# A change to a kernel

A Trainium2 kernel in raw Bass. Each change is traced through the code before it is run; then its result is given, and at the end why.

## The inputs

From the reference program:

~~~python
D_MODEL = 1024
BATCH = 1
SEQ = 512
DEPTH = 2
GRID_W = 64
CTX_LEN = 256
N_MIXERS = 4
HEAD_DIM = 64
ATTN_SCALE = HEAD_DIM ** -0.5
ROPE_THETA = 10000.0
NORM_EPS = 1e-6
Q_BLOCK = 128
N_MOD = 6
DA_HEADS = D_MODEL // (2 * HEAD_DIM)
NA_HEADS = D_MODEL // HEAD_DIM
NA_ROWS_MAX = 8
NA_COLS = 16
LRU_WIDTH = D_MODEL
LRU_BLOCK = 256
LRU_BLOCKS = LRU_WIDTH // LRU_BLOCK
LRU_CONV = 4
LRU_C = 8.0
GQA_Q_HEADS = D_MODEL // HEAD_DIM
GQA_KV_HEADS = GQA_Q_HEADS // 4
D_FF = 4 * D_MODEL
N_META = 16
BLOCK = 128
WINDOW = 128
RET_HEADS = 8
RET_QK_DIM = D_MODEL // 16
RET_V_DIM = D_MODEL // 8
ATT_Q_HEADS = 8
ATT_KV_HEADS = 2
ATT_GROUP = ATT_Q_HEADS // ATT_KV_HEADS
ATT_HEAD_DIM = D_MODEL // 16
ROPE_DIM = ATT_HEAD_DIM // 4
ROPE_THETA_2 = 500000.0
XPOS_THETA = 10000.0
D_FF_2 = 4 * D_MODEL
EPS = 1e-6
NEG_INF = -1e30
RET_QK = RET_HEADS * RET_QK_DIM
RET_V = RET_HEADS * RET_V_DIM
ATT_Q = ATT_Q_HEADS * ATT_HEAD_DIM
ATT_KV = ATT_KV_HEADS * ATT_HEAD_DIM
def setup_inputs(seed=0):
    out = dict(first_inputs(seed))
    for name, value in second_inputs(seed + 1).items():
        if name != "x":
            out[name + "_2"] = value
    return out
def setup_inputs(seed=0):
    import zlib
    import numpy as np
    out = dict(_drawn_inputs(seed))
    spreads = {}
    factors = {'norm1_g': 7.991,
     'a_q_norm_g': 8.0,
     'a_k_norm_g': 8.0,
     'a_lambda_q1': 4.96,
     'a_lambda_k1': 7.683,
     'a_lambda_q2': 4.882,
     'a_lambda_k2': 6.884,
     'a_subln_g': 3.7,
     'b_q_norm_g': 8.0,
     'b_k_norm_g': 8.0,
     'b_rpb': 23.563,
     'norm_mix_post_2': 7.536,
     'norm_ff_pre_2': 2.99,
     'norm_ff_post_2': 9.009,
     'attn_sink_2': 8.0}
    for name, (base, spread) in spreads.items():
        noise = np.random.default_rng([zlib.crc32(name.encode()), seed]).standard_normal(out[name].shape)
        drawn = base * np.exp(spread * noise) if base else spread * noise
        out[name] = jnp.asarray(drawn.astype(out[name].dtype))
    for name, factor in factors.items():
        out[name] = (out[name] * factor).astype(out[name].dtype)
    return out
~~~

## The kernel

This version passes the check below. Parts that the changes do not touch are left out, as marked.

~~~python
import itertools
from contextlib import ExitStack
import numpy as np
import concourse.bass as bass
from concourse import mybir
F32 = mybir.dt.float32
F32R = mybir.dt.float32r
ALU = mybir.AluOpType
ACT = mybir.ActivationFunctionType
AX = mybir.AxisListType.X
P = 128
D = 1024
KT = D // P
N_LAT, N_CTX, N_META = 512, 256, 16
N_ALL = N_LAT + N_CTX
N_HYB = N_META + N_LAT
# ... lines 17 to 20 left out
NEG = -1e30
LAM_INIT = 0.8 - 0.6 * float(np.exp(-0.3 * 0))
# ... lines 23 to 32 left out
N_VEC = _at
# ... lines 34 to 53 left out
    def then_inc(self, sem, value):
        return self
    def wait_ge(self, sem, value):
        return self
    def matmul(self, *a, **k):
        return self
    transpose = activation = tensor_tensor = tensor_scalar = scalar_tensor_tensor = matmul
    tensor_reduce = tensor_copy = reciprocal = memset = bn_stats = bn_aggr = dma_start = matmul
class Signals:
    def __init__(self, new):
        self.new, self.sems, self.count, self.place, self.newest = new, {}, {}, {}, {}
    def begin(self):
        self.count, self.newest = {}, {}
    def tick(self, sem, *events, by=1):
        if sem not in self.sems:
            self.sems[sem] = self.new("s_" + sem)
        self.count[sem] = self.count.get(sem, 0) + by
        here = (self.sems[sem], self.count[sem])
        self.newest[sem.split("_")[0]] = here
        for event in events:
            self.place[event] = here
        return self.sems[sem], by
    def at(self, *event):
        return self.place.get(event, (None, 0))
    def note(self, engine, *event):
        if engine in self.newest:
            self.place[event] = self.newest[engine]
# ... lines 81 to 83 left out
    def wait_ge(self, sem, value):
        if value > self.passed.get(id(sem), 0):
            self.passed[id(sem)] = value
            self.engine.wait_ge(sem, value)
# ... lines 88 to 124 left out
def run(pieces):
    for _ in pieces:
        pass
# ... lines 128 to 152 left out
def cost_T(tok, kt=KT):
# ... lines 154 to 159 left out
def program(nc, t):
    stack = ExitStack()
    with stack:
        base = nc.sbuf_base + (-nc.sbuf_base) % 64
        limit = nc.sbuf_top
        def sb(name, shape, dt, offset):
            size = int(np.prod(shape[1:])) * 4
            assert base + offset + size <= limit, (name, base + offset + size - limit)
            return nc.alloc_sbuf_tensor_at(name, shape, dt, offset=base + offset)
        CH = KT * P * 4
        N_RAW, N_SPLIT, LOOK = 3, 3, 2
# ... lines 171 to 173 left out
        o_h = o_x + KT * (N_META + N_ALL) * 4
        HB = KT * N_ALL * 4
        o_r = o_h + 2 * HB
# ... lines 177 to 183 left out
        X = sb("residual", [P, KT, N_META + N_ALL], F32, o_x)
        SCR = sb("scratch", [P, 6, N_ALL], F32, o_scr)
# ... lines 186 to 190 left out
        SHARED = con("shape_constants", t["con_shared"].shape[1])
        VEC = con("vectors", N_VEC)
        ident, perm_axial = SHARED[:, 0:128], SHARED[:, 128:256]
        col_in, col_out = SHARED[:, 256:320], SHARED[:, 320:384]
        ones, pair_ones, quarters = SHARED[:, 384:385], SHARED[:, 385:387], SHARED[:, 387:389]
        near = con("modulation_or_window_mask", 3 * P)[:, :]
        CS = near[:, 0:8 * 32]
        csp = CS.rearrange("p (k s) -> p k s", s=32)
        ROWS = [near[:, 8 * 32:8 * 32 + P], con("mod_rows", P)[:, :]]
        MOD = [con(f"mod{i}", 96) for i in range(2)]
        GS = con("gain_scale", 16)
        LOGD = con("log_decay", 32)
        LAMN = con("neg_lambda", 1)
        SUBG = con("subln_gain", 1)
# ... lines 205 to 210 left out
        SMALL = con("small", 32)
# ... lines 212 to 214 left out
        def vec(name, j=0, n=1):
            return VEC[:, VEC_COLS[name] + j:VEC_COLS[name] + j + n]
# ... lines 217 to 222 left out
        H_HI = sb("h_hi", [P, KT, N_ALL], F32R, o_h)
        H_LO = sb("h_lo", [P, KT, N_ALL], F32R, o_h + HB)
# ... lines 225 to 236 left out
        SQH = SCR[:, 4:6, :]
# ... lines 238 to 264 left out
        near_meta = near_meta[0:N_META]
        W_S = SCR[:, :, :].rearrange("p a b -> p (a b)")
        S_ = [W_S[:, 416 * i:416 * i + 416] for i in range(2)]
        P_ = [W_S[:, 832 + 416 * i:832 + 416 * i + 416] for i in range(2)]
        PT = [W_S[:, 1664 + 512 * i:1664 + 512 * i + 512] for i in range(2)]
# ... lines 270 to 275 stand in the diff
        ALL, LAT, HYBRID = Tokens(N_ALL), Tokens(N_LAT), Tokens(N_HYB)
        ROW_TILES = [(N_META + P * i, P) for i in range(4)] + [(0, N_META)]
        DIFF = [(hh, qt) for hh in range(2) for qt in range(6)]
# ... lines 279 to 295 left out
        def segments(n):
            return [(0, N_LAT, 0)] + ([(N_LAT, n, 1)] if n > N_LAT else [])
        def x_all(k, n):
            return X[:, k, N_META:N_META + n]
        def x_hyb(k):
            return X[:, k, 0:N_HYB]
        def mod(layer, v, k, s):
            j = 2 * (KT * v + k) + s
            return MOD[layer][:, j:j + 1]
# ... lines 305 to 307 left out
        order, number, split_slot, done_with, pair_of = [], {}, {}, {}, {}
        def tensor_program(e):
# ... lines 310 to 319 left out
            def take(job):
                turn[0] += 1
                assert len(taken) < 3
                while turn[0] % 3 in taken:
                    turn[0] += 1
                p = turn[0] % 3
                if holder[p] is not None:
                    e.wait_ge(*at("free", holder[p]))
                holder[p] = job
                taken.add(p)
                pair_of[job] = p
                return PAIR[p]
            def close(job):
                taken.discard(pair_of[job])
# ... lines 334 to 365 left out
            def product_N(job, key, xhi, xlo, tiles, ready):
# ... lines 367 to 372 left out
                for t_, (lo, c, to) in enumerate(tiles):
                    for k in range(KT):
# ... lines 375 to 377 left out
                        for i, (a, b) in enumerate(((h, xhi), (h, xlo), (l, xhi))):
                            m = e.matmul(view[0:c, to:to + P], b[:, k, lo:lo + c], a[:, k, :],
                                         start=(k == 0 and i == 0), stop=(k == KT - 1 and i == 2))
                    if t_ == len(tiles) - 1:
                        m.then_inc(*tick("pe_product", ("prod", job)))
                        done_with[n] = ("prod", job)
                    yield 24 * 2 * P * COL
                close(job)
            def row_statistics(norm, tok):
                e.wait_ge(*at("sum", norm, KT - 1))
                stat_bank(("stat", norm))
                for i, (lo, n) in enumerate(tok.tiles):
                    m = e.matmul(STAT[0:n, i:i + 1], SCR[:, 5, lo:lo + n], ones,
                                 start=(i == 0), stop=True, skip_group_check=True)
                m.then_inc(*tick("pe_row", ("stat", norm)))
                job = ("bc", norm)
                view = take(job)
                e.wait_ge(*at("ri", norm))
                for i, (lo, n) in enumerate(tok.tiles):
                    m = e.matmul(view[:, lo:lo + n], spread(RI[0:n, i:i + 1], P), ident[0:n, 0:n],
                                 start=True, stop=True)
                m.then_inc(*tick("pe_row", ("bc", norm)))
                close(job)
            def normed(norm):
                return lambda k: (("hh", norm, k), ("hl", norm, k))
            def modulation(layer, m_from, m_to):
                for m0 in range(m_from, m_to, 2):
                    job = ("mod", layer, m0)
                    view = take(job)
                    for i in range(2):
                        n = weight((f"w_mod{layer}", m0 + i), split=False)
                        w = raw[n % N_RAW]
                        e.wait_ge(*at("raw", n))
                        e.wait_ge(*at("cs"))
# ... lines 412 to 414 left out
                        m.then_inc(*tick("pe_mod", ("modp", layer, m0 + i)))
                        done_with[n] = ("modp", layer, m0 + i)
                        yield 0.7
                    for i in range(2):
                        e.wait_ge(*at("rows", layer, m0 + i))
                        e.matmul(view[:, 512 * i + 256:512 * i + 258], ROWS[i][:, :], quarters, start=True,
# ... lines 421 to 426 stand in the diff
                def finish(hh, kind):
                    x = QK[b][:, 2 * kind + hh, 0:tok[kind].n]
                    sq = SQH[:, (2 * hh + kind) % 2, 0:tok[kind].n]
# ... lines 430 to 585 left out
            def mlp(name, xhi, xlo, hid, tok, w1, w2, ready, side=()):
# ... lines 587 to 592 left out
                    for m in range(KT):
                        run(product_T(("w2", name, q, m), (w2, KT * q + m), hid[0], hid[1], tok,
                                      lambda k: (("mh", name, q, k), ("ml", name, q, k))))
                        next(side, None)
# ... lines 597 to 603 stand in the diff
                mlp(("mlp", layer), H_HI, H_LO, HID, tok, f"w_mlp1_{layer}", f"w_mlp2_{layer}",
                    normed(("n2", layer)), side2)
            def rotate(job, x, perm, copied):
                view = take(job)
                e.wait_ge(*copied)
                e.wait_ge(*at("tables"))
                for lo, hi, to in HYBRID.spans:
# ... lines 611 to 613 left out
            def hybrid_layer(layer):
# ... lines 615 to 700 left out
                def turn_weights(i):
# ... lines 702 to 708 left out
                    e.transpose(view[0:N_META, 384:384 + nq], Pr[:, 1:17], ident[0:nq, 0:nq]).then_inc(
# ... lines 710 to 743 left out
                note("pe", "fence", "mixo", layer, "pe")
                for m_ in range(KT):
                    run(product_T(("mixo", layer, m_), (f"w_mix_o{layer}", m_), U_HI, U_LO, HYBRID,
                                  lambda k: (("xh", layer, k), ("xl", layer, k))))
                row_statistics(("mix", layer), HYBRID)
                row_statistics(("ff", layer), HYBRID)
                note("pe", "fence", "ff", layer, "pe")
# ... lines 751 to 758 stand in the diff
            note("pe", "fence", "hybrid", "pe")
            for layer in range(2):
                hybrid_layer(layer)
            note("pe", "all", "pe")
        def scalar_program(e):
            split_to = [0]
            def split_ahead(job_weight):
                i, ahead, n = job_weight, LOOK, job_weight
                while ahead and i + 1 < len(order) and i + 1 < n + N_RAW:
                    i += 1
                    ahead -= order[i][1]
                while split_to[0] <= i and split_to[0] < len(order):
                    n = split_to[0]
                    split_to[0] += 1
                    if order[n][1]:
                        s = split_slot[n]
                        kt = source(order[n][0]).shape[1] // P
                        e.wait_ge(*at("raw", n))
                        if s >= N_SPLIT:
                            e.wait_ge(*at(*done_with[by_slot[s - N_SPLIT]]))
                        e.activation(whi[s % N_SPLIT][:, 0:kt, :], raw[n % N_RAW][:, 0:kt, :], ACT.Copy).then_inc(
                            *tick("act_split", ("hi", n)))
# ... lines 781 to 789 left out
            def view_of(job):
                return PAIR[pair_of[job]] if job in pair_of else PAIR[0]
            def fence(*name):
                note("act", "fence", *name, "act")
                for other in OTHERS:
                    e.wait_ge(*at("fence", *name, other))
            def square(norm, before, k, x, done):
                n = x.shape[-1]
                e.wait_ge(*done)
                if k == 0:
                    e.wait_ge(*at("stat", before))
                    e.activation(SCR[:, 5, 0:n], x, ACT.Square).then_inc(*tick("act_norm", ("sq", norm, 0)))
                else:
                    e.wait_ge(*(at("sum", norm, k - 1) if k > 1 else at("sum", before, KT - 1)))
                    e.activation(SCR[:, 4, 0:n], x, ACT.Square).then_inc(*tick("act_norm", ("sq", norm, k)))
            def normalise(norm, shift_of, segs, hhi):
                n = segs[-1][1]
                for k in range(KT):
                    tmp = SCR[:, k % 2, 0:n]
                    e.wait_ge(*at("nt", norm, k))
                    for a, b, s in segs:
                        if shift_of is None:
                            m = e.activation(hhi[:, k, a:b], tmp[:, a:b], ACT.Copy)
# ... lines 813 to 818 stand in the diff
                    for i in range(2):
                        if order:
                            split_ahead(number[f"w_mod{layer}", m0 + i])
                        e.wait_ge(*at("modp", layer, m0 + i))
                        e.wait_ge(*(at("modq", layer, m0 + i - 2) if m0 else at("modq", layer - 1, 46 + i)))
                        e.activation(ROWS[i][:, :], view[:, 512 * i:512 * i + P], ACT.Copy).then_inc(
                            *tick("act_mod", ("rows", layer, m0 + i)))
                        yield 0.7
                    yield 0.2
            def project_heads(layer, g, w):
# ... lines 829 to 832 left out
                for hh in range(2):
                    for kind in range(2):
# ... lines 835 to 841 left out
                        e.activation(QK[b][:, 2 * kind + hh, 0:n], view[:, 0:n], ACT.Copy,
                                     scale=vec(gains[kind])).then_inc(*tick("act_proj", ("xq", layer, g, hh, kind)))
                        e.wait_ge(*(at("hst", layer, g, hh - 1, kind) if hh else
                                    at("hst", layer, g - 1, 1, kind) if g else at("stat", ("n1", layer))))
                        e.activation(SQH[:, (2 * hh + kind) % 2, 0:n], view[:, 0:n], ACT.Square).then_inc(
# ... lines 847 to 850 left out
                for hh in range(2):
# ... lines 852 to 854 left out
                    e.activation(V[b][:, :, P * hh:P * hh + P],
                                 view_of(job)[:, 0:N_ALL].rearrange("p (j c) -> p j c", c=P), ACT.Copy).then_inc(
# ... lines 857 to 982 left out
            def mlp(name, hid, tok, w1, w2, finish, side=()):
                side = iter(side)
                n = tok.n
                for q in range(4):
                    for m in range(KT):
# ... lines 988 to 993 left out
                        e.activation(tok.sbuf(SCR[:, j, 0:n]), tok.psum(view_of(job)), ACT.Relu).then_inc(
# ... lines 995 to 997 left out
                        e.activation(hid[0][:, m, 0:n], SCR[:, 2 + j, 0:n], ACT.Copy).then_inc(
# ... lines 999 to 1001 left out
                        run(product_T((w2, KT * q + m), tok))
                        finish(q, m)
                        next(side, None)
# ... lines 1005 to 1011 stand in the diff
                fence("mlp", layer)
                def finish(q, m):
                    if q == 3 and layer == 0:
                        square(("n1", 1), ("n2", 0), m, x_all(m, tok.n), at("xm", layer, q, m))
                mlp(("mlp", layer), HID, tok, f"w_mlp1_{layer}", f"w_mlp2_{layer}", finish, side2)
            def hybrid_layer(layer):
# ... lines 1018 to 1020 left out
                def ret_project(g):
                    b = g % 2
                    for kind, dst, sc in ((0, RQ, SCALE), (1, RK, 1.0)):
# ... lines 1024 to 1028 left out
                        e.activation(HYBRID.sbuf(dst[:, b, :]), HYBRID.psum(view_of(job)), ACT.Copy, scale=sc).then_inc(
                            *tick("act_proj", ("rx", layer, g, kind), ("free", job)))
                    for hh in range(2):
# ... lines 1032 to 1037 left out
                        e.activation(RV[b][0:N_META, 4, cols], view_of(job)[0:N_META, 512:640], ACT.Copy).then_inc(
# ... lines 1039 to 1147 left out
                for m_ in range(KT):
                    e.activation(OR_HI[:, m_, :], OR[:, m_, :], ACT.Copy).then_inc(*tick("act_split", ("rh", layer, m_)))
                for m_ in range(4):
                    e.activation(OA_HI[:, m_, :], OA[:, m_, :], ACT.Copy).then_inc(*tick("act_split", ("ah", layer, m_)))
                for m_ in range(KT):
                    j = m_ % 2
                    for part, gate, wo, kt in ((0, 30 + m_, (f"w_ret_o{layer}", m_), KT),
# ... lines 1155 to 1160 left out
                        e.activation(HYBRID.sbuf(TMP[:, 2 * part + j, :]), HYBRID.psum(view_of(job)),
                                     ACT.Sigmoid).then_inc(*tick("act_mix", ("gsig", layer, m_, part), ("free", job)))
                        run(product_T(wo, HYBRID, kt))
                fence("mixo", layer)
                for k in range(KT):
                    e.activation(U_HI[:, k, :], OR[:, k, :], ACT.Copy).then_inc(*tick("act_split", ("xh", layer, k)))
                for m_ in range(KT):
# ... lines 1168 to 1170 left out
                    e.activation(HYBRID.sbuf(MO[:, m_, :]), HYBRID.psum(view_of(job)), ACT.Copy).then_inc(
# ... lines 1172 to 1178 left out
                def finish(q, m):
                    if q == 0:
                        job = ("w2", ("ffn", layer), q, m)
                        e.wait_ge(*at("prod", job))
                        e.activation(HYBRID.sbuf(OR[:, m, :]), HYBRID.psum(view_of(job)), ACT.Copy).then_inc(
                            *tick("act_mlp", ("ffx", layer, 0, m), ("free", job)))
                    if q == 3:
                        square(("post", layer), ("ff", layer), m, OR[:, m, :], at("ffx", layer, 3, m))
                mlp(("ffn", layer), HYB_HID, HYBRID, f"w_ff1_{layer}", f"w_ff2_{layer}", finish)
# ... lines 1188 to 1213 stand in the diff
        NORMS = [("n1", 0), ("n2", 0), ("n1", 1), ("n2", 1)]
        NORMS += [(name, i) for i in range(2) for name in ("pre", "mix", "ff", "post")]
        norm_before = dict(zip(NORMS, [("none", 0)] + NORMS))
        def vector_program(e):
            split_to = [0]
            def split_ahead(n):
                i, ahead, last = n, LOOK, n + N_RAW
                while ahead and i + 1 < len(order) and i + 1 < last:
                    i += 1
                    ahead -= order[i][1]
                while split_to[0] <= i and split_to[0] < len(order):
                    n = split_to[0]
                    split_to[0] += 1
                    if order[n][1]:
                        s = split_slot[n] % N_SPLIT
                        kt = source(order[n][0]).shape[1] // P
                        e.wait_ge(*at("hi", n))
                        e.tensor_tensor(wlo[s][:, 0:kt, :], raw[n % N_RAW][:, 0:kt, :],
                                        whi[s][:, 0:kt, :].bitcast(F32), ALU.subtract).then_inc(
                            *tick("dve_split", ("lo", n)))
# ... lines 1234 to 1239 left out
            def view_of(job):
                return PAIR[pair_of[job]]
            def fence(*name):
                note("dve", "fence", *name, "dve")
                for other in OTHERS:
                    e.wait_ge(*at("fence", *name, other))
            def mean_square(norm, tok):
                tiles = len(tok.tiles)
                last = tok.tiles[-1][1]
                full = tiles if last == P else tiles - 1
                e.wait_ge(*at("cs0"))
                e.wait_ge(*at("stat", norm))
                e.wait_ge(*at("ri", norm_before[norm]))
                m = e.tensor_scalar(RS[:, 0:full], STAT[:, 0:full], 1.0 / D, EPS, ALU.mult, ALU.add)
                if full < tiles:
                    m = e.tensor_scalar(RS[0:last, full:tiles], STAT[0:last, full:tiles], 1.0 / D, EPS,
                                        ALU.mult, ALU.add)
                m.then_inc(*tick("dve_norm", ("rs", norm), ("free", ("stat", norm))))
            def normalise(norm, x_of, gain_of, shift_of, segs, hhi, hlo):
                n = segs[-1][1]
                view = view_of(("bc", norm))
                def low(k):
                    tmp = SCR[:, k % 2, 0:n]
                    if shift_of is None and k % 2:
                        return
                    e.wait_ge(*at("hh", norm, k))
                    for a, b, s in segs:
                        if shift_of is None:
                            m = e.tensor_tensor(hlo[:, k, a:b], tmp[:, a:b], hhi[:, k, a:b].bitcast(F32), ALU.subtract)
                        else:
                            m = e.scalar_tensor_tensor(
                                out=hlo[:, k, a:b], in0=tmp[:, a:b], scalar=shift_of(k, s),
                                in1=hhi[:, k, a:b].bitcast(F32), op0=ALU.add, op1=ALU.subtract)
                    m.then_inc(*tick("dve_norm", ("hl", norm, k)))
                e.wait_ge(*at("bc", norm))
                for k in range(KT):
                    tmp = SCR[:, k % 2, 0:n]
                    if k > 1:
                        e.wait_ge(*at("hl", norm, k - 2))
# ... lines 1279 to 1282 left out
                    m.then_inc(*tick("dve_norm", ("nt", norm, k), ("free", ("bc", norm))))
# ... lines 1284 to 1286 left out
            def modulation(layer, m_from, m_to):
                for m0 in range(m_from, m_to, 2):
                    view = view_of(("mod", layer, m0))
                    for i in range(2):
                        split_ahead(number[f"w_mod{layer}", m0 + i])
                        yield 0.7
                    for i in range(2):
                        m, c = m0 + i, 512 * i + 256
                        e.wait_ge(*at("modq", layer, m))
                        e.tensor_scalar(MOD[layer][:, 2 * m:2 * m + 2], view[:, c:c + 2],
# ... lines 1297 to 1302 stand in the diff
                e.wait_ge(*at("modd", layer, KT * (v + 1) - 1))
                e.wait_ge(*at("nt", norm_before[norm], KT - 1))
                for s in range(2):
                    m = e.scalar_tensor_tensor(out=gs[:, :, s], in0=sc[:, :, s], scalar=1.0,
                                               in1=vec(gain, KT * layer, KT), op0=ALU.add, op1=ALU.mult)
                m.then_inc(*tick("dve_norm", ("gs", norm)))
                e.wait_ge(*at("gs", norm))
            def norm_layer(layer, norm, gain, v_shift, v_scale, n):
                gain_scale(layer, norm, gain, v_scale)
                mean_square(norm, Tokens(n))
                normalise(norm, lambda k: x_all(k, n), lambda k, s: GS[:, 2 * k + s:2 * k + s + 1],
                          lambda k, s: mod(layer, v_shift, k, s), segments(n), H_HI, H_LO)
            def add_residual(layer, v, k, job, n, event, earlier):
                view = view_of(job)
                e.wait_ge(*at("prod", job))
                e.wait_ge(*at("modd", layer, 47))
# ... lines 1319 to 1322 left out
                m.then_inc(*tick("dve_norm", event, ("free", job)))
            def project_heads(layer, g, w):
# ... lines 1325 to 1328 left out
                def finish(hh, kind):
                    if layer == 0:
# ... lines 1331 to 1335 left out
                        e.tensor_tensor(r1, view_of(job)[:, 0:N_LAT], AXS, ALU.mult).then_inc(
# ... lines 1337 to 1339 left out
                        e.tensor_tensor(xl, r1, r2, ALU.add).then_inc(*tick("dve_proj", ("xr", layer, g, hh, kind)))
# ... lines 1341 to 1486 left out
            def mlp(name, hid, tok, w1, w2, finish, side=()):
                side = iter(side)
                n = tok.n
                for q in range(4):
                    for m in range(KT):
# ... lines 1492 to 1497 left out
                        e.tensor_tensor(SCR[:, 2 + j, 0:n], SCR[:, j, 0:n], SCR[:, j, 0:n], ALU.mult).then_inc(
                            *tick("dve_mlp", ("msq", name, q, m)))
                        e.wait_ge(*at("mh", name, q, m))
                        e.tensor_tensor(hid[1][:, m, 0:n], SCR[:, 2 + j, 0:n], hid[0][:, m, 0:n].bitcast(F32),
                                        ALU.subtract).then_inc(*tick("dve_mlp", ("ml", name, q, m)))
                        next(side, None)
                    for m in range(KT):
                        run(product_T((w2, KT * q + m), tok))
                        finish(q, m)
                        next(side, None)
# ... lines 1508 to 1514 stand in the diff
                name = ("mlp", layer)
                def finish(q, m):
                    add_residual(layer, 5, m, ("w2", name, q, m), n, ("xm", layer, q, m),
                                 at("xm", layer, q - 1, m))
                mlp(name, HID, q_tokens(layer), f"w_mlp1_{layer}", f"w_mlp2_{layer}", finish, side2)
            def rotate(x, job, sin, j, earlier, cos_part, event):
# ... lines 1521 to 1524 left out
                e.tensor_tensor(HYBRID.sbuf(r1), HYBRID.psum(view_of(job)), HYBRID.sbuf(sin), ALU.mult).then_inc(
# ... lines 1526 to 1528 left out
                e.tensor_tensor(x, r1, r2, ALU.add).then_inc(*tick("dve_proj", event))
            def post_norm(norm, y, gain):
                mean_square(norm, HYBRID)
                view = view_of(("bc", norm))
                e.wait_ge(*at("bc", norm))
                for k in range(KT):
# ... lines 1535 to 1537 left out
                    e.scalar_tensor_tensor(out=tmp, in0=y[:, k, :], scalar=gain(k), in1=view[:, 0:N_HYB],
                                           op0=ALU.mult, op1=ALU.mult).then_inc(
                        *tick("dve_norm", ("pt", norm, k), ("free", ("bc", norm))))
                    e.wait_ge(*at("pt", norm, k))
                    e.tensor_tensor(x_hyb(k), x_hyb(k), tmp, ALU.add).then_inc(*tick("dve_norm", ("px", norm, k)))
            def hybrid_layer(layer):
# ... lines 1544 to 1685 left out
                for m_ in range(4):
                    e.wait_ge(*at("ah", layer, m_))
                    e.tensor_tensor(OA_LO[:, m_, :], OA[:, m_, :], OA_HI[:, m_, :].bitcast(F32),
                                    ALU.subtract).then_inc(*tick("dve_split", ("al", layer, m_)))
                for m_ in range(KT):
                    j = m_ % 2
                    for part, gate, wo, kt in ((0, 30 + m_, (f"w_ret_o{layer}", m_), KT),
# ... lines 1693 to 1699 left out
                        e.tensor_tensor(HYBRID.sbuf(s_), HYBRID.psum(view_of(job)), HYBRID.sbuf(s_), ALU.mult).then_inc(
                            *tick("dve_mix", ("gated", layer, m_, part), ("free", job)))
                    e.wait_ge(*at("gated", layer, m_, 1))
                    e.tensor_tensor(OR[:, m_, :], TMP[:, j, :], TMP[:, 2 + j, :], ALU.add).then_inc(
                        *tick("dve_mix", ("mixed", layer, m_)))
                fence("mixo", layer)
                for k in range(KT):
                    e.wait_ge(*at("xh", layer, k))
                    e.tensor_tensor(U_LO[:, k, :], OR[:, k, :], U_HI[:, k, :].bitcast(F32), ALU.subtract).then_inc(
# ... lines 1709 to 1716 left out
                def finish(q, m):
                    if q:
# ... lines 1719 to 1721 left out
                        e.tensor_tensor(HYBRID.sbuf(OR[:, m, :]), HYBRID.psum(view_of(job)), HYBRID.sbuf(OR[:, m, :]),
                                        ALU.add).then_inc(*tick("dve_mlp", ("ffx", layer, q, m), ("free", job)))
                mlp(("ffn", layer), HYB_HID, HYBRID, f"w_ff1_{layer}", f"w_ff2_{layer}", finish)
                post_norm(("post", layer), OR, lambda k: vec("ff_post", KT * layer + k))
            e.memset(RS[:, :], 1.0)
            e.memset(MV[:, :], 1.0)
            e.memset(HS[:, :], 1.0)
# ... lines 1729 to 1751 stand in the diff
            fence("hybrid")
            for layer in range(2):
                hybrid_layer(layer)
            note("dve", "all", "dve")
        def pool_program(e):
            def fence(*name):
                note("pool", "fence", *name, "pool")
                for other in OTHERS:
                    e.wait_ge(*at("fence", *name, other))
            def add_square(norm, k, n):
                if k:
                    e.wait_ge(*at("sq", norm, k))
                    e.wait_ge(*at("sum", norm, k - 1))
                    e.tensor_tensor(SCR[:, 5, 0:n], SCR[:, 5, 0:n], SCR[:, 4, 0:n], ALU.add).then_inc(
                        *tick("pool_norm", ("sum", norm, k)))
            def inverse_rms(norm, tok):
# ... lines 1768 to 1770 left out
                e.wait_ge(*at("bc", norm_before[norm]))
                e.tensor_tensor(RI[:, 0:tiles], RS[:, 0:tiles], EXPO[:, 0:tiles], ALU.pow).then_inc(
                    *tick("pool_norm", ("ri", norm)))
            def normalise_odd(norm):
                for k in range(1, KT, 2):
                    e.wait_ge(*at("hh", norm, k))
                    e.tensor_tensor(U_LO[:, k, :], SCR[:, 1, 0:N_HYB], U_HI[:, k, :].bitcast(F32),
                                    ALU.subtract).then_inc(*tick("pool_norm", ("hl", norm, k)))
            def modulation(m_from, m_to):
                for m0 in range(m_from, m_to, 2):
                    yield 0.7
                    yield 0.7
                    yield 0.2
# ... lines 1784 to 1888 left out
            def hybrid_layer(layer):
# ... lines 1890 to 1925 left out
                def win_project(*tiles):
                    for i in tiles:
# ... lines 1928 to 1932 left out
                        e.tensor_tensor(TMP[:, 2 + i % 2, :], x, tab(2), ALU.mult).then_inc(
# ... lines 1934 to 1944 left out
                def score(i):
# ... lines 1946 to 1949 left out
                    e.tensor_copy(S_[i % 2][0:nq, 0:1], vec("sink", 8 * layer + 2 * pr + sub)[0:nq]).then_inc(
# ... lines 1951 to 1960 left out
                for k in range(KT):
                    add_square(("ff", layer), k, N_HYB)
# ... lines 1963 to 1965 left out
                for m_ in range(KT):
                    add_square(("post", layer), m_, N_HYB)
                inverse_rms(("post", layer), HYBRID)
# ... lines 1969 to 1983 stand in the diff
            fence("hybrid")
            e.dma_start(near, t["con_near"]).then_inc(*tick("dma_table", by=16))
            e.dma_start(TAB[:, :], t["con_hybrid"]).then_inc(*tick("dma_table", ("tables",), by=16))
            for k in range(KT):
                add_square(("pre", 0), k, N_HYB)
            for layer in range(2):
# ... lines 1990 to 1996 stand in the diff
                    e.wait_ge(*at("hi", n - N_RAW))
                    e.wait_ge(*at("lo", n - N_RAW))
                elif n >= N_RAW:
                    e.wait_ge(*at(*done_with[n - N_RAW]))
                e.dma_start(raw[n % N_RAW][:, 0:kt, :].rearrange("p k c -> p (k c)"), src).then_inc(
                    *tick(f"dma_raw{n % N_RAW}", ("raw", n), by=16))
            for engine in OTHERS:
                e.wait_ge(*at("all", engine))
            e.dma_start(t["out"], X[:, :, N_META:N_META + N_LAT]).then_inc(*tick("dma_out", ("stored",), by=16))
# ... lines 2006 to 2041 left out
def shape_constants():
# ... lines 2043 to 2062 left out
    quarters = (i[:, None] % 32 == np.arange(2)[None, :]).astype(f)
    shared = np.concatenate([np.eye(P, dtype=f), axial, inside, (1 - inside) * f(NEG),
                             ones, pair_ones, quarters], axis=1).astype(f)
    tok = np.arange(N_LAT)
# ... lines 2067 to 2083 left out
def layout(a):
# ... lines 2085 to 2088 left out
    rows = lambda x: np.ascontiguousarray(x.reshape(-1, KT, P).transpose(2, 1, 0))
# ... lines 2090 to 2127 left out
~~~

## The check

Each version is built for the chip and then run in the instruction-level simulator with its race detector on. The run must end, and the outputs must be finite and agree with the reference within bounds. A version can fail by a data race, a semaphore race, a deadlock, NaN or inf, wrong values, a read of memory that it has not written, or a refusal by the build. The simulator fills memory that was never written with NaN and refuses most reads of bytes that still belong to an earlier tile.

## Change 1, to the kernel above

~~~diff
--- before.py
+++ after.py
@@ -270,6 +270,9 @@
         QUERY_PAD = W_S[:, 2688:2944].rearrange("p (s c) -> p s c", s=2)
         def tab(j):
             return TAB[:, N_HYB * j:N_HYB * (j + 1)]
+        FIRST = [sb("first_weight0", [P, KT, P], F32, o_h + 2 * HB - CH)]
+        FIRST += [sb(f"first_weight{i}", [P, KT, P], F32, o_r + (i - 1) * CH) for i in range(1, 2 * KT)]
+        FIRST_ROWS = [SCR[:, 1 + i, 0:2 * P] for i in range(2)]
         signals = Signals(lambda name: stack.enter_context(nc.semaphore(name)))
         tick, at, note = signals.tick, signals.at, signals.note
         OTHERS = ("pe", "act", "dve", "pool")
@@ -421,6 +424,35 @@
                                  stop=True).then_inc(*tick("pe_mod", ("modq", layer, m0 + i)))
                     close(job)
                     yield 0.2
+            def first_norm():
+                norm = ("n1", 0)
+                def rows(k):
+                    job = ("mod0", k)
+                    view = take(job)
+                    e.wait_ge(*at("first", k))
+                    e.wait_ge(*at("cs"))
+                    for i in range(2):
+                        for c in range(KT):
+                            m = e.matmul(view[32 * (c % 4):32 * (c % 4) + 32, P * i:P * i + P], csp[:, c, :],
+                                         FIRST[2 * k + i][:, c, :], start=(c < 4), stop=(c >= 4))
+                    m.then_inc(*tick("pe_mod", ("modp0", k)))
+                    return view
+                def columns_of(k, view):
+                    e.wait_ge(*at("shared"))
+                    e.wait_ge(*at("rows0", k))
+                    for i in range(2):
+                        m = e.matmul(view[:, 512 + 2 * i:514 + 2 * i], FIRST_ROWS[k % 2][:, P * i:P * i + P], quarters,
+                                     start=True, stop=True)
+                    m.then_inc(*tick("pe_mod", ("modq0", k)))
+                    close(("mod0", k))
+                view = rows(0)
+                for k in range(KT):
+                    behind = view
+                    if k + 1 < KT:
+                        view = rows(k + 1)
+                    if k == 1:
+                        row_statistics(norm, ALL)
+                    columns_of(k, behind)
             def project_heads(layer, g, w, ready):
                 tok = {0: q_tokens(layer), 1: ALL}
                 b = g % 2
@@ -597,7 +629,10 @@
                 run(side)
             def diffusion_layer(layer, side1, side2):
                 tok = q_tokens(layer)
-                row_statistics(("n1", layer), ALL)
+                if layer == 0:
+                    first_norm()
+                else:
+                    row_statistics(("n1", layer), ALL)
                 attention_layer(layer, side1)
                 row_statistics(("n2", layer), tok)
                 note("pe", "fence", "mlp", layer, "pe")
@@ -751,8 +786,6 @@
                 mlp(("ffn", layer), U_HI, U_LO, HYB_HID, HYBRID, f"w_ff1_{layer}", f"w_ff2_{layer}",
                     normed(("ff", layer)))
                 row_statistics(("post", layer), HYBRID)
-            run(modulation(0, 0, 2 * KT))
-            note("pe", "fence", "begin", "pe")
             diffusion_layer(0, modulation(0, 2 * KT, 6 * KT), modulation(1, 0, 6 * KT))
             note("pe", "fence", "next", "pe")
             diffusion_layer(1, (), ())
@@ -813,6 +846,34 @@
                         else:
                             m = e.activation(hhi[:, k, a:b], tmp[:, a:b], ACT.Identity, bias=shift_of(k, s))
                     m.then_inc(*tick("act_norm", ("hh", norm, k)))
+            def first_norm():
+                norm = ("n1", 0)
+                e.wait_ge(*at("x"))
+                e.wait_ge(*at("ctx"))
+                for k in range(KT):
+                    if k > 2:
+                        e.wait_ge(*at("sum", norm, k - 2))
+                    to = SCR[:, 3 + k % 2, :] if k else SCR[:, 5, :]
+                    e.activation(to, x_all(k, N_ALL), ACT.Square).then_inc(*tick("act_norm", ("sq", norm, k)))
+                e.wait_ge(*at("lam2"))
+                e.activation(SMALL[:, 2:4], SMALL[:, 0:2], ACT.Exp).then_inc(*tick("act_begin", ("lam3",)))
+                e.activation(LOGD[:, :], vec("decay", 0, 32), ACT.Exp).then_inc(*tick("act_begin", ("decay",)))
+                def high(k):
+                    e.wait_ge(*at("nt", norm, k))
+                    for a, b, s in segments(N_ALL):
+                        m = e.activation(H_HI[:, k, a:b], SCR[:, k % 2 * 4, a:b], ACT.Identity, bias=mod(0, 0, k, s))
+                    m.then_inc(*tick("act_norm", ("hh", norm, k)))
+                for k in range(KT):
+                    e.wait_ge(*at("modp0", k))
+                    if k > 1:
+                        e.wait_ge(*at("modq0", k - 2))
+                    e.activation(FIRST_ROWS[k % 2], view_of(("mod0", k))[:, 0:2 * P], ACT.Copy).then_inc(
+                        *tick("act_mod", ("rows0", k)))
+                    if k == 3 and order:
+                        split_ahead(0)
+                    if k:
+                        high(k - 1)
+                high(KT - 1)
             def modulation(layer, m_from, m_to):
                 for m0 in range(m_from, m_to, 2):
                     view = view_of(("mod", layer, m0))
@@ -1005,7 +1066,10 @@
                 run(side)
             def diffusion_layer(layer, side1, side2):
                 tok = q_tokens(layer)
-                normalise(("n1", layer), lambda k, s: mod(layer, 0, k, s), segments(N_ALL), H_HI)
+                if layer == 0:
+                    first_norm()
+                else:
+                    normalise(("n1", layer), lambda k, s: mod(layer, 0, k, s), segments(N_ALL), H_HI)
                 attention_layer(layer, side1)
                 e.wait_ge(*at("fence", "mlp", layer, "pe"))
                 normalise(("n2", layer), lambda k, s: mod(layer, 3, k, s), segments(tok.n), H_HI)
@@ -1188,26 +1252,17 @@
                 if layer == 0:
                     for k in range(KT):
                         square(("pre", 1), ("post", 0), k, x_hyb(k), at("px", ("post", 0), k))
-            if order:
-                split_ahead(0)
             for s, v in enumerate(("c", "c_ctx")):
-                e.wait_ge(*at("in"))
+                e.wait_ge(*at("vec"))
                 e.wait_ge(*at("cs0"))
                 m = e.activation(csp[:, :, s], vec(v, 0, 8), ACT.Silu)
             m.then_inc(*tick("act_begin", ("cs",)))
-            e.activation(LOGD[:, :], vec("decay", 0, 32), ACT.Exp).then_inc(*tick("act_begin", ("decay",)))
-            e.wait_ge(*at("lam2"))
-            e.activation(SMALL[:, 2:4], SMALL[:, 0:2], ACT.Exp).then_inc(*tick("act_begin", ("lam3",)))
-            for k in range(KT):
-                square(("n1", 0), ("none", 0), k, x_all(k, N_ALL), at("in"))
-            run(modulation(0, 0, 2 * KT))
-            fence("begin")
             diffusion_layer(0, modulation(0, 2 * KT, 6 * KT), modulation(1, 0, 6 * KT))
             fence("next")
             diffusion_layer(1, (), ())
             fence("hybrid")
             for k in range(KT):
-                square(("pre", 0), ("n2", 1), k, x_hyb(k), (None, 0))
+                square(("pre", 0), ("n2", 1), k, x_hyb(k), at("meta"))
             for layer in range(2):
                 hybrid_layer(layer)
             note("act", "all", "act")
@@ -1297,6 +1352,56 @@
                                         vec("b_mod", 48 * layer + m), None, ALU.add).then_inc(
                             *tick("dve_mod", ("modd", layer, m), ("free", ("mod", layer, m0))))
                     yield 0.2
+            def first_norm():
+                norm = ("n1", 0)
+                for k in range(1, KT):
+                    e.wait_ge(*at("sq", norm, k))
+                    e.wait_ge(*at("sum", norm, k - 1))
+                    e.tensor_tensor(SCR[:, 5, :], SCR[:, 5, :], SCR[:, 3 + k % 2, :], ALU.add).then_inc(
+                        *tick("dve_norm", ("sum", norm, k)))
+                mean_square(norm, ALL)
+                e.wait_ge(*at("lam3"))
+                e.tensor_tensor(SMALL[:, 4:5], SMALL[:, 3:4], SMALL[:, 2:3], ALU.subtract).then_inc(
+                    *tick("dve_begin", ("lam4",)))
+                e.wait_ge(*at("lam4"))
+                e.tensor_scalar(LAMN[:, :], SMALL[:, 4:5], LAM_INIT, None, ALU.subtract)
+                e.wait_ge(*at("decay"))
+                e.tensor_scalar(LOGD[:, :], LOGD[:, :], -1.0, None, ALU.mult)
+                e.tensor_scalar(SUBG[:, :], vec("subln"), 1.0 - LAM_INIT, None, ALU.mult).then_inc(
+                    *tick("dve_begin", ("subg",), ("logd",)))
+                e.wait_ge(*at("subg"))
+                view = view_of(("bc", norm))
+                ms = MOD[0][:, 0:4 * KT].rearrange("p (v k s) -> p v k s", v=2, s=2)
+                bias = vec("b_mod", 0, 2 * KT).rearrange("p (v k) -> p v k", v=2)
+                def low(k):
+                    e.wait_ge(*at("hh", norm, k))
+                    for a, b, s in segments(N_ALL):
+                        m = e.scalar_tensor_tensor(
+                            out=H_LO[:, k, a:b], in0=SCR[:, k % 2 * 4, a:b], scalar=mod(0, 0, k, s),
+                            in1=H_HI[:, k, a:b].bitcast(F32), op0=ALU.add, op1=ALU.subtract)
+                    m.then_inc(*tick("dve_norm", ("hl", norm, k)))
+                for k in range(KT):
+                    e.wait_ge(*at("modq0", k))
+                    e.tensor_tensor(ms[:, :, k, :], view_of(("mod0", k))[:, 512:516].rearrange("p (v s) -> p v s", v=2),
+                                    bias[:, :, k:k + 1].to_broadcast([P, 2, 2]), ALU.add).then_inc(
+                        *tick("dve_mod", ("modd", 0, k), ("free", ("mod0", k))))
+                    e.wait_ge(*at("modd", 0, k))
+                    e.tensor_scalar(GS[:, 2 * k:2 * k + 2], ms[:, 1, k, :], 1.0, vec("norm1", k), ALU.add,
+                                    ALU.mult).then_inc(*tick("dve_mod", ("gs0", k)))
+                    e.wait_ge(*at("gs0", k))
+                    e.wait_ge(*at("bc", norm))
+                    if k > 1:
+                        e.wait_ge(*at("hl", norm, k - 2))
+                    for a, b, s in segments(N_ALL):
+                        m = e.scalar_tensor_tensor(
+                            out=SCR[:, k % 2 * 4, a:b], in0=x_all(k, N_ALL)[:, a:b],
+                            scalar=GS[:, 2 * k + s:2 * k + s + 1], in1=view[:, a:b], op0=ALU.mult, op1=ALU.mult)
+                    m.then_inc(*tick("dve_norm", ("nt", norm, k), ("free", ("bc", norm))))
+                    if k == 3:
+                        split_ahead(0)
+                    if k:
+                        low(k - 1)
+                low(KT - 1)
             def gain_scale(layer, norm, gain, v):
                 gs = GS[:, :].rearrange("p (k s) -> p k s", s=2)
                 sc = MOD[layer][:, 2 * KT * v:2 * KT * (v + 1)].rearrange("p (k s) -> p k s", s=2)
@@ -1508,7 +1613,10 @@
                 run(side)
             def diffusion_layer(layer, side1, side2):
                 n = q_tokens(layer).n
-                norm_layer(layer, ("n1", layer), "norm1", 0, 1, N_ALL)
+                if layer == 0:
+                    first_norm()
+                else:
+                    norm_layer(layer, ("n1", layer), "norm1", 0, 1, N_ALL)
                 attention_layer(layer, side1)
                 norm_layer(layer, ("n2", layer), "norm2", 3, 4, n)
                 fence("mlp", layer)
@@ -1729,23 +1837,10 @@
             e.memset(CS[:, :], 0.0).then_inc(*tick("dve_begin", ("cs0",)))
             lam = SCR[:, 0, 0:256].rearrange("p (a c) -> p a c", a=4)
             both = SCR[:, 1, 0:128].rearrange("p (a c) -> p a c", a=2)
-            split_ahead(0)
-            e.wait_ge(*at("in"))
+            e.wait_ge(*at("lambdas"))
             e.tensor_tensor(both, lam[:, 0::2, :], lam[:, 1::2, :], ALU.mult).then_inc(*tick("dve_begin", ("lam1",)))
             e.wait_ge(*at("lam1"))
             e.tensor_reduce(SMALL[:, 0:2], both, AX, ALU.add).then_inc(*tick("dve_begin", ("lam2",)))
-            e.wait_ge(*at("decay"))
-            e.tensor_scalar(LOGD[:, :], LOGD[:, :], -1.0, None, ALU.mult).then_inc(*tick("dve_begin", ("logd",)))
-            e.wait_ge(*at("lam3"))
-            e.tensor_tensor(SMALL[:, 4:5], SMALL[:, 3:4], SMALL[:, 2:3], ALU.subtract).then_inc(
-                *tick("dve_begin", ("lam4",)))
-            e.wait_ge(*at("lam4"))
-            e.tensor_scalar(LAMN[:, :], SMALL[:, 4:5], LAM_INIT, None, ALU.subtract)
-            e.tensor_scalar(SUBG[:, :], vec("subln"), 1.0 - LAM_INIT, None, ALU.mult).then_inc(
-                *tick("dve_begin", ("subg",)))
-            e.wait_ge(*at("subg"))
-            run(modulation(0, 0, 2 * KT))
-            fence("begin")
             diffusion_layer(0, modulation(0, 2 * KT, 6 * KT), modulation(1, 0, 6 * KT))
             fence("next")
             diffusion_layer(1, (), ())
@@ -1969,15 +2064,11 @@
                 if layer == 0:
                     for k in range(KT):
                         add_square(("pre", 1), k, N_HYB)
-            for dst, name in ((SHARED[:, :], "con_shared"), (VEC[:, :], "vec"), (SCR[:, 0, 0:256], "lambdas"),
-                              (X[:, :, 0:N_META], "meta"), (X[:, :, N_META:N_META + N_LAT], "x"),
-                              (X[:, :, N_META + N_LAT:], "ctx")):
-                e.dma_start(dst, t[name]).then_inc(*tick("dma_in", ("in",), by=16))
+            e.dma_start(SHARED[:, :], t["con_shared"]).then_inc(*tick("dma_shared", ("shared",), by=16))
+            e.dma_start(SCR[:, 0, 0:256], t["lambdas"]).then_inc(*tick("dma_lambdas", ("lambdas",), by=16))
+            e.dma_start(X[:, :, 0:N_META], t["meta"]).then_inc(*tick("dma_meta", ("meta",), by=16))
             e.memset(EXPO[:, :], -0.5).then_inc(*tick("pool_norm", ("expo",)))
             e.dma_start(LCL[:, 0:1024], t["con_axial"]).then_inc(*tick("dma_table", ("axial",), by=16))
-            for k in range(KT):
-                add_square(("n1", 0), k, N_ALL)
-            fence("begin")
             diffusion_layer(0, modulation(2 * KT, 6 * KT))
             fence("next")
             diffusion_layer(1, ())
@@ -1990,7 +2081,18 @@
                 hybrid_layer(layer)
             note("pool", "all", "pool")
         def sync_program(e):
+            e.dma_start(VEC[:, :], t["vec"]).then_inc(*tick("dma_vec", ("vec",), by=16))
+            e.dma_start(X[:, :, N_META:N_META + N_LAT], t["x"]).then_inc(*tick("dma_x", ("x",), by=16))
+            e.dma_start(X[:, :, N_META + N_LAT:], t["ctx"]).then_inc(*tick("dma_ctx", ("ctx",), by=16))
+            def first_weights(*ks):
+                for k in ks:
+                    for i in range(2):
+                        e.dma_start(FIRST[2 * k + i][:, :, :].rearrange("p k c -> p (k c)"),
+                                    t["w_mod0"][KT * i + k]).then_inc(*tick(f"dma_first{k}", ("first", k), by=16))
+            first_weights(0, 1, 2, 3)
             for n, (key, split) in enumerate(order):
+                if n == N_RAW:
+                    first_weights(4, 5, 6, 7)
                 src = source(key)
                 kt = src.shape[1] // P
                 if n >= N_RAW and order[n - N_RAW][1]:
~~~

### Trace

1. The hunks in order.
 - Setup: `FIRST` holds 16 tiles [P, 8, 128] of 4096 bytes; `FIRST[0]` sits at `o_h + 2*HB - CH`, the others from `o_r`. `FIRST_ROWS` is SCR rows 1 and 2, columns 0:256.
 - PE: `first_norm` with jobs `("mod0", k)`, events `modp0`, `modq0`, and `row_statistics` at k == 1. `run(modulation(0, 0, 16))` and the fence "begin" go.
 - Scalar: `first_norm` with squares into SCR rows 5, 4, 3, the exps, `rows0` and `high`. Start-up waits become `vec`, `lambdas`, and `square(("pre",0))` gains `at("meta")`.
 - Vector: `first_norm` with the sums, `mean_square`, the lambda chain, `modd`, `gs0`, `nt`, `low`.
 - Pool: one DMA semaphore per input; `add_square(("n1",0))` and the fence go.
 - Sync: vec, x and ctx loads, `first_weights(0..3)`, then (4..7) at n == 3.

2. Space of `FIRST`. CH = 8*128*4 = 4096 and HB = 8*768*4 = 24576. Tile 0 covers the last 4096 bytes of H_LO, whose row k takes 3072 bytes; the tile covers bytes 20480 to 24576, so the end of row 6 (from 18432) and row 7. Tiles 1 to 15 cover 61440 bytes from `o_r = o_h + 2*HB`. The first writer of H_LO row 6 is `low(6)`, which waits `("hh",0,6)`, after `modp0` of 6, hence after tile 0 was read by PE in k = 0. That overlap closes.

3. What lies in the 61440 bytes from `o_r`? LCL is loaded by pool with `con_axial` before the first norm, 4096 bytes per partition; raw, whi, wlo also have places. Their offsets are in left-out lines 171 to 183, so an overlap with the tables or ring cannot be read. The sync order shows intent: weights 0 to 2 of `order` load before `first_weights(4..7)`, so the ring does not lie under the tiles, or it would be overwritten in sequence. The next users of the `o_r` region are `project_heads` writes (QK, V), issued after `high(7)` on ACT, which follows `modp0` of 7. DVE's QK writes wait on products. Those close.

4. Does removing `order` entries shift the weight numbering? `modulation(0,0,16)` issued `weight(("w_mod0", m))` for 0 to 15. Now `order` starts at attention weights. `split_ahead(0)` on ACT at k == 3 walks LOOK = 2 further split weights, n up to 2. It waits `raw` 0, 1, 2, which sync issues before `first_weights(4..7)`. It stands before `high(2)`, and raw loads need nothing for n < 3. DVE `split_ahead(0)` waits `hi`, issued by ACT at k = 3 before `high(2)`. DVE at k = 3 first needs `modq0` 3, whose PE step needs `rows0` 3, issued on ACT before the split. At that point `nt` 3 needs `hl` 1, given by `low(1)` at k = 2 and needing `high(1)` at ACT's k = 2. No cycle. Sync at n == 3 blocks on nothing before `first_weights(4..7)`, as the call precedes the waits.

5. PE pairs. `take` gives three PAIR views. rows(0), rows(1) take two; at k = 1 the loop takes rows(2), so `taken` is {mod0 1, mod0 2} after mod0 0 closed. `row_statistics` then takes a third for `bc`: `len(taken) < 3` holds with 2 before it. The view cycle: job 0 p1, job 1 p2, job 2 p0 and bc must skip p2 and p0: turn 4 gives p1, held by mod0 0, waits `free` of mod0 0, ticked by DVE at `modd 0 0`. Here DVE runs the sums and `mean_square` before its k = 0 step. `mean_square` waits `("stat", n1)`, issued by PE in `row_statistics` before `take(job)`. So stat comes first, DVE then reaches k = 0, `modq0` 0 was already issued by PE at k = 0, and p1 is freed. `bc` follows. No cycle. `stat_bank` holds a separate bank by its name.

6. Next rows(3) at k = 2: taken {mod0 2, ...} with mod0 1 closed; turn 5 is p2, holder mod0 1, freed by `modd` 1 on DVE. DVE at k = 1 follows k = 0, which waits `bc`; `bc` is issued earlier. `low(0)` comes after `nt` 1, so `modd` 1 is reached. At rows(4), k = 3: turn 6 p0, holder mod0 2, `modd` 2: DVE first runs `low(0)` at k = 1, needing `hh` 0 from ACT at k = 1 after `rows0` 1, fine. rows(5), k = 4: turn 7 p1, holder bc. That wait uses `at("free", ("bc", norm))`. The event is re-placed at every `nt` k, so the final value is `nt` 7.

7. Does that deadlock? `place` keeps the last tick, so `at("free", ("bc", ("n1",0)))` is the count at `nt` 7. PE at k = 4 issuing rows(5) would then wait for `nt` 7, while `nt` 7 needs `modq0` 7 from PE. Does `take` skip p1? Skipping needs p1 in `taken`, and `close(job)` in `row_statistics` discards it. Recount in full: `turn` starts in a left-out line, but relative slots suffice. Slots a, b, c: mod0 0 a, mod0 1 b, at k = 1 mod0 2 c, bc on a. mod0 3 (k = 2): b, since mod0 1 closed at end of k = 1. mod0 4 (k = 3): turn goes to c; mod0 2 closed at end of k = 2, so c is free. mod0 5 (k = 4): next is a; taken is {mod0 4: c}, because mod0 3 closed at end of k = 3. Slot a is not skipped.

8. Can the k = 1 order differ? `view = rows(k+1)` precedes `row_statistics`, and `columns_of(1)` follows it, so at `row_statistics` taken = {b, c} and a is forced. The holder at mod0 5 is `("bc", norm)`. PE waits `free` for bc before any matmul of rows(5), which blocks `columns_of(4)`. DVE at k = 4 waits `modq0` 4, never issued.

9. Is the wait really the last tick? `for event in events: self.place[event] = here` overwrites. The programs are traced at least twice (the dummy engine class and `if order` show a first pass), and forward waits such as `at("free", holder[p])` on PE need placement from a complete pass. During the real pass, PE may be traced with `place` from the previous complete pass, giving the value after `nt` 7. If PE were traced earlier in the same pass, the stored value is still the final one from the previous pass. Other values would need an unseen reset, and `begin` clears only `count` and `newest`.

10. Semantically bc's PSUM view is read by every `nt` k up to 7, as `in1=view[:, a:b]`. So any correct wait for slot a must await `nt` 7, and mod0 5 needs slot a. Only a wrong early release could avoid the stop, and then it would be a race. `assert len(taken) < 3` sees nothing, as closed is not freed.

11. Remaining places, briefly. SCR: `nt` uses rows 0 and 4; row 4 squares k = 1, 3, 5, 7 were summed before `mean_square`'s wait on `("stat", n1)`, which PE ticks after its wait on `sum` 7. FIRST_ROWS row 1 against `both` in row 1: ACT passed `lam2` first. Row 0 lambdas are consumed before `nt` 0 by `lam1`. PE's matmul `view[32*(c%4):...]` with start on c < 4 uses four separate quadrants; i = 1's start clears bits of the same bank after i = 0 finished, so data remains. These close.

12. Forecast: the certain fault is the cycle PE rows(5) waits `free` of bc (`nt` 7), DVE `nt` 4 waits `modq0` 4, PE behind it. It is met on every schedule, before any output. The unseen placement of LCL under `FIRST` ranks below. The run should stall inside the first norm.

Verdict before the run: it deadlocks (chance of passing: 5 in 100).

### Result

The version deadlocked.

~~~text
DeadlockException: Deadlock detected!
simulate(): machine quiescent with 20 timeline(s) still parked — deadlock:
  core 0 I-260: parked on SemWait { wait: SyncWait { sync_type: semaphore, id: 115, ant_name: Some("s_dve_norm"), wait_mode: sem_ge_imm, wait_value: Some(22), wait_reg: None }, receive_overhead_ns: 12 }
  core 0 I-30225: parked on SemWait { wait: SyncWait { sync_type: semaphore, id: 100, ant_name: Some("s_pe_mod"), wait_mode: sem_ge_imm, wait_value: Some(10), wait_reg: None }, receive_overhead_ns: 8 }
  core 0 I-35012: parked on SemWait { wait: SyncWait { sync_type: semaphore, id: 100, ant_name: Some("s_pe_mod"), wait_mode: sem_ge_imm, wait_value: Some(11), wait_reg: None }, receive_overhead_ns: 7 }
[cut]
~~~

## Why change 1 failed

Another version passed the same check. Against the failing version:

~~~diff
--- before.py
+++ after.py
@@ -386,7 +386,7 @@
                         done_with[n] = ("prod", job)
                     yield 24 * 2 * P * COL
                 close(job)
-            def row_statistics(norm, tok):
+            def row_statistics(norm, tok, held=False):
                 e.wait_ge(*at("sum", norm, KT - 1))
                 stat_bank(("stat", norm))
                 for i, (lo, n) in enumerate(tok.tiles):
@@ -400,7 +400,8 @@
                     m = e.matmul(view[:, lo:lo + n], spread(RI[0:n, i:i + 1], P), ident[0:n, 0:n],
                                  start=True, stop=True)
                 m.then_inc(*tick("pe_row", ("bc", norm)))
-                close(job)
+                if not held:
+                    close(job)
             def normed(norm):
                 return lambda k: (("hh", norm, k), ("hl", norm, k))
             def modulation(layer, m_from, m_to):
@@ -451,8 +452,9 @@
                     if k + 1 < KT:
                         view = rows(k + 1)
                     if k == 1:
-                        row_statistics(norm, ALL)
+                        row_statistics(norm, ALL, True)
                     columns_of(k, behind)
+                close(("bc", norm))
             def project_heads(layer, g, w, ready):
                 tok = {0: q_tokens(layer), 1: ALL}
                 b = g % 2
~~~

`row_statistics` ended with `close(job)`, so the `bc` view left `taken` although every `nt` reads it as `in1=view[:, a:b]`. `take` rotates over three views. `bc` gets the view of `("mod0", 0)`. The jobs for k = 2, 3 and 4 use the other two, so `rows(5)`, issued at k = 4, lands on `bc`'s view and waits for its `free`. That event is ticked in every `nt`, and `self.place[event] = here` keeps the last one.

Counting `dve_norm`: seven sums, `rs` = 8, `nt` 0 = 9, `nt` 1 = 10, then two ticks per k, so `nt` 7 = 22, the value at I-260 (likely PE). On `pe_mod`, `modp0` 5 is 10 and `modq0` 4 is 11: likely ACT and DVE, parked behind PE. DVE cannot reach `nt` 7 without `modq0` 4, which PE issues only after `rows(5)`.

With `held=True` and the late `close(("bc", norm))`, `rows(5)` skips that view and takes the one of `("mod0", 3)`, released at `modd` 3. This cures the cycle. In the original kernel `run(modulation(0, 0, 2 * KT))` finished before `row_statistics`. The deciding rule is the code's: `take` waits for the previous holder's release. The waits are real semaphore waits in in-order programs, so a chip would hang too; not run.

The trace in hindsight. The forecast was right. Steps 6 to 8 decided it, and step 12 names the cycle the message shows: value 22 is `nt` 7 and value 11 is `modq0` 4. Two details are false, and neither changes the result. Step 5 says "bc must skip p2 and p0"; turn 4 gives p1 at once, with nothing skipped. Step 1 lists the wait on `lambdas` under Scalar; the diff puts it in the vector program, and the scalar program waits on `vec`, `x`, `ctx` and `lam2`. Step 3 rested on left-out offsets and inferred intent from the sync order; step 5 trusted the name `stat_bank`, and the starting value of `turn` is not printed. The repaired version passes with the `FIRST` tiles unchanged, so the overlap doubt of step 3 drew no objection from this check.

To carry over. When a change interleaves new jobs with a long-lived view in a rotating allocator, run the rotation until it returns to that view and check whether the release it waits for depends on work queued behind the same wait.
